# A change to a kernel

A Trainium2 kernel in raw Bass. Each change is traced through the code before it is run; then its result is given, and at the end why.

## The inputs

From the reference program:

~~~python
D_MODEL = 1024
BATCH = 1
SEQ = 512
DEPTH = 2
DEC_BATCH = 8
DEC_SEQ = 8
PAST_LEN = 512
PAGE_SIZE = 128
HEAD_DIM = 64
ML_HEADS = 4
RW_HEADS = 4
NSA_HEADS = 8
NSA_KV_HEADS = 2
NSA_GROUP = NSA_HEADS // NSA_KV_HEADS
ML_WIDTH = ML_HEADS * HEAD_DIM
RW_WIDTH = RW_HEADS * HEAD_DIM
NSA_WIDTH = NSA_HEADS * HEAD_DIM
KV_WIDTH = NSA_KV_HEADS * HEAD_DIM
MIX_WIDTH = ML_WIDTH + RW_WIDTH + NSA_WIDTH
ML_CHUNK = 64
ML_CONV = 4
ML_NORM_EPS = 1e-6
RW_LORA_W = 64
RW_LORA_A = 64
RW_LORA_G = 128
RW_GN_EPS = 64e-5
CMP_LEN = 32
CMP_STRIDE = 16
CMP_HID = 128
SEL_BLOCK = 64
SEL_TOPN = 8
WINDOW = 512
Q_BLOCK = 64
ROPE_THETA = 10000.0
D_FF = 2816
N_EXPERTS = 8
TOP_K = 2
D_EXP = 1408
RMS_EPS = 1e-6
NEG = -1e30
SEL_NEG = -1e9
FORCE_BONUS = 1e3
ML_COLS = 4 * ML_WIDTH + 2 * ML_HEADS
RW_COLS = 3 * RW_WIDTH + RW_LORA_W + RW_LORA_A + RW_LORA_G
NSA_COLS = NSA_WIDTH + 6 * KV_WIDTH + 3 * NSA_HEADS
N_IN = ML_COLS + RW_COLS + NSA_COLS
~~~

The reference program's inputs, by name, type and shape:

~~~text
x_prompt: float32 [1, 512, 1024]
x_sample: float32 [8, 8, 1024]
cache_nsa_kv: float32 [2, 40, 128, 4, 2, 64]
cache_win_kv: float32 [2, 8, 512, 2, 2, 64]
state_mlstm_C: float32 [2, 8, 4, 64, 64]
state_mlstm_n: float32 [2, 8, 4, 64]
state_mlstm_m: float32 [2, 8, 4]
state_mlstm_conv: float32 [2, 8, 3, 512]
state_rwkv_S: float32 [2, 8, 4, 64, 64]
state_rwkv_shift: float32 [2, 8, 1024]
page_table: int32 [8, 4]
norm_mix_w: float32 [2, 1024]
w_in: float32 [2, 1024, 3360]
ml_conv_w: float32 [2, 4, 512]
ml_conv_b: float32 [2, 512]
ml_b_i: float32 [2, 4]
ml_b_f: float32 [2, 4]
ml_norm_w: float32 [2, 256]
rw_mu: float32 [2, 1024]
rw_w0: float32 [2, 256]
rw_w2: float32 [2, 64, 256]
rw_a0: float32 [2, 256]
rw_a2: float32 [2, 64, 256]
rw_g2: float32 [2, 128, 256]
rw_k_k: float32 [2, 256]
rw_k_a: float32 [2, 256]
rw_r_k: float32 [2, 4, 64]
rw_ln_w: float32 [2, 256]
rw_ln_b: float32 [2, 256]
nsa_cmp_pos: float32 [2, 2, 32, 64]
nsa_cmp_w1: float32 [2, 2, 2048, 128]
nsa_cmp_w2: float32 [2, 2, 128, 64]
w_out: float32 [2, 1024, 1024]
norm_ffn_w: float32 [2, 1024]
ffn_w1: float32 [1, 1024, 2816]
ffn_w3: float32 [1, 1024, 2816]
ffn_w2: float32 [1, 2816, 1024]
moe_router: float32 [1, 1024, 8]
moe_w1: float32 [1, 8, 1024, 1408]
moe_w3: float32 [1, 8, 1024, 1408]
moe_w2: float32 [1, 8, 1408, 1024]
norm_final_w: float32 [1024]
~~~

## The kernel

This version passes the check below. Parts that the changes do not touch are left out, as marked.

~~~python
from contextlib import ExitStack
import numpy as np
import concourse.bass as bass
from concourse import mybir
F32 = mybir.dt.float32
F32R = mybir.dt.float32r
I32 = mybir.dt.int32
ALU = mybir.AluOpType
ACT = mybir.ActivationFunctionType
AX = mybir.AxisListType
P = 128
D = 1024
KD = D // P
SEQ = 512
NB = 8
TS = 8
NS_TOK = NB * TS
T = SEQ + NS_TOK
HALF = T // 2
PT = SEQ // P
TILES = [(i * P, P) for i in range(PT)] + [(SEQ, NS_TOK)]
DEPTH = 2
PAST = 512
PAGES = PAST // P
HD = 64
# ... lines 26 to 29 left out
FC = 11
NEG = -1e30
SCALE = HD ** -0.5
CQ, CK, CV, CO = 0, 2, 4, 6
CR, CWA, CRK, CRV, CG = 8, 10, 11, 13, 15
CNQ, CCK, CCV, CSK, CSV, CWK, CWV, CGATE = 16, 20, 21, 22, 23, 24, 25, 26
NCH = 27
# ... lines 37 to 121 left out
class Chain:
    def __init__(self, eng, sem):
        self.eng, self.sem, self.n = eng, sem, 0
    def __call__(self, ins, *signals):
# ... lines 126 to 128 left out
        for s in signals:
            self.eng.sem_inc(s, 1)
# ... lines 131 to 145 left out
def build(nc, A):
    with ExitStack() as ctx:
        sems = {}
        FIRST = ("mix_norm", "proj_", "w_in_", "conv_", "shift_", "f_", "exp_args", "m_rows", "rows_", "m_out", "ml_",
# ... lines 150 to 152 left out
        def S(name):
            if name not in sems:
                part = name.startswith(FIRST)
                if part or name.startswith(SECOND):
                    if used[part] == len(shared):
                        shared.append(ctx.enter_context(nc.semaphore(f"part_{len(shared)}")))
                    sems[name] = shared[used[part]]
                    used[part] += 1
                else:
                    sems[name] = ctx.enter_context(nc.semaphore(name))
            return sems[name]
# ... lines 164 to 176 left out
        cols_buf = put_at("cols_buf", NCH * T, place["cols"])
        small = put_at("small", 1400, place["small"])
        h_buf = put_at("h_buf", 5 * 2 * 256, place["h"])
        arena = put_at("arena", ARENA, place["arena"])
        page_buf = put_at("page_buf", NB * PAGES, place["page"], I32, 1)
        UNIT = FC * P
# ... lines 183 to 189 left out
        ps_buf = ctx.enter_context(nc.psum_tensor("ps_buf", [P, 8, 512], F32))
# ... lines 191 to 193 left out
        ident = tb("ident")
# ... lines 195 to 200 left out
        cols = cols_buf[:, :].rearrange("p (k t) -> p k t", t=T)
        HB = h_buf[:, :].rearrange("p (m i c) -> p m i c", m=2, i=5)
# ... lines 203 to 234 left out
        def bank(i, n=512, rows=P):
            return ps_buf[0:rows, i, 0:n]
        sync = nc.sync
# ... lines 238 to 244 stand in the diff
        rwpad = sp1.take(8, 1 + SEQ + NB * 9)
        def pad_p(pad, c, h, j, n=SEQ):
# ... lines 247 to 252 left out
        GT = sp2.take(5, P)
        qs = sp2.take(2, T)
        qmask = sp2.take(NB, NS_TOK)
        v1 = sp2.take(5, 260)
        wk = sp2.take(5, 256)
        DT = sp2.take(512)
        STb = sp2.take(512)
        Cp = sp2.take(260)
# ... lines 261 to 278 left out
        TK = tk_flat.rearrange("p (i c) -> p i c", i=5)
        XU = sp3.take(2, 256)
        S0 = sp3.take(256)
        mid = sp3.take(2, 4)
        RW_AT = (0, CR * T)
        M1 = [cols_buf[:, c:c + 1024].rearrange("p (h c) -> p h c", h=4) for c in RW_AT]
        M2 = [cols_buf[:, c + 1024:c + 2048].rearrange("p (h c) -> p h c", h=4) for c in RW_AT]
        Dm = [cols_buf[:, c + 2048:c + 2560] for c in RW_AT]
        Dt = [cols_buf[:, c + 2560:c + 3072] for c in RW_AT]
        S0s = sp3.take(2, NB, P)
        rmask = sp3.take(NB, 64)
# ... lines 290 to 294 left out
        def kr(j, i, which, n, lo=0, hi=P):
            o = 2 * TILES[i][0] + which * n
            return KR[lo:hi, j, o:o + n]
# ... lines 298 to 324 left out
        qrot = Space(cols_buf, 0, 4 * T).take(4, T)
        sp6 = Space(arena, 9 * UNIT, XL_AT)
# ... lines 327 to 333 left out
        htmp = Space(cols_buf, 2 * FC * T, NCH * T).take(2, T)
        def raw(slot, nk):
            return arena[:, slot * UNIT:slot * UNIT + nk * P]
# ... lines 337 to 346 stand in the diff
        def halves(v):
            return v.rearrange("p (a t) -> p a t", a=2)
# ... lines 349 to 353 left out
        def unit_products(slot, nk, size, xh, xl, b, before=None):
            wh = part(slot, 0, nk, size).rearrange("p (k c) -> p k c", c=P)
            wl = part(slot, 1, nk, size).rearrange("p (k c) -> p k c", c=P)
            for k in range(nk):
                if before:
                    before(k)
                for n_, (w, m) in enumerate(((wh, xh), (wh, xl), (wl, xh))):
                    f_, l_ = k == 0 and n_ == 0, k == nk - 1 and n_ == 2
# ... lines 362 to 364 left out
        def meet(eng, who):
            eng.drain().then_inc(S("phase_ended"), 1)
            meets[who] += 1
            eng.wait_ge(S("phase_ended"), 3 * meets[who])
        def norm_act(a, tag, rs, final=False):
            ac = nc.scalar
            for k in range(KD):
# ... lines 372 to 377 stand in the diff
                for k in range(KD):
                    ac.wait_ge(S(tag + "_scaled"), k + 1)
                    a(ac.copy(XH[:, k, :], ntmp[:, k % 3, :]), S(tag + "_hi"))
        def norm_pe(tag):
            for k in range(KD):
                nc.tensor.wait_ge(S(tag + "_squares"), k + 1)
                last = wide(6, tb("ones"), squares[:, k, :], k == 0, k == KD - 1)
# ... lines 385 to 400 left out
        def proj_sp(l):
            for c in range(NCH):
                if c >= 3:
                    sync.wait_ge(S("proj_split"), c - 2)
                sync.dma_start(raw(c % 3, KD), A["w_in"][l * NCH + c].rearrange("p k c -> p (k c)"))\
                    .then_inc(S(f"w_in_{c % 3}"), 16)
        def proj_hi(a, c):
# ... lines 408 to 418 stand in the diff
                if c >= 3:
                    nc.tensor.wait_ge(S("proj_out"), c - 2)
                b = 2 + 2 * (c % 3)
                unit_products(c % 2, KD, KD * P, XH, XL, b,
# ... lines 423 to 430 stand in the diff
                    proj_hi(a, c + 2)
# ... lines 432 to 434 left out
                if c < 4 or 8 <= c < 16:
                    pad, k, h = (qkpad, c, 3) if c < 4 else (rwpad, c - 8, 1)
                    a(nc.scalar.copy(pad[:, k, h:h + HALF], bank(b, HALF)))
                    a(nc.scalar.copy(pad[:, k, h + HALF:h + SEQ], bank(b + 1, rest)))
                    a(nc.scalar.copy(pad_s(pad, k, h, h), s64), S("proj_out"))
# ... lines 440 to 443 left out
                else:
                    a(nc.scalar.copy(halves(cols[:, c, :]), two(b)), S("proj_out"))
# ... lines 446 to 488 left out
        def rows_dve(v):
# ... lines 490 to 521 left out
            v(ve.tensor_tensor(til(RT), G[0:4, 0:SEQ].rearrange("p (c t) -> p c t", t=P),
                               seg12[0:4, 0, 0:4].unsqueeze(2).to_broadcast([4, 4, P]), ALU.add))
            v(ve.tensor_tensor(seg(RT), G[0:4, SEQ:T].rearrange("p (b t) -> p b t", t=TS),
                               seg12[0:4, 0, 4:12].unsqueeze(2).to_broadcast([4, NB, TS]), ALU.add), S("exp_args"))
            v(ve.tensor_copy(seg12[0:4, 2, 0:4], R[0:4, RM, P - 1:SEQ:P]))
            v(ve.tensor_copy(seg12[0:4, 2, 4:12], R[0:4, RM, SEQ + TS - 1:T:TS]), S("m_out"))
        def rows_act(a):
            ac = nc.scalar
            ac.wait_ge(S("rows_start"), 1)
            a(ac.activation(G[96:120, :], cols[64:88, CGATE, :], ACT.Sigmoid))
            ac.wait_ge(S("f_abs"), 1)
# ... lines 533 to 562 stand in the diff
                    last = pe.matmul(o, ident[0:n, 0:n], mask, start=False, stop=True)
                last.then_inc(S("ml_logd"), 1)
                for h in range(4):
                    j, f = h // 2, h % 2
                    last = pe.matmul(ps_buf[0:n, 1 + f, j * n:j * n + n], cols[64 * f:64 * f + 64, CK + j, t0:t0 + n],
                                     cols[64 * f:64 * f + 64, CQ + j, t0:t0 + n], start=True, stop=True)
# ... lines 569 to 572 left out
                else:
                    pe.wait_ge(S("ml_state"), i + 1)
                for j in range(2):
                    o = ps_buf[0:n, 3, j * 130:j * 130 + 130]
                    if i < 4:
                        pe.matmul(o, qs[:, j, t0:t0 + n], Cp[:, j * 130:j * 130 + 130], start=True, stop=False)
# ... lines 579 to 585 left out
                    for f in range(2):
                        last = pe.matmul(ps_buf[0:n, 3, j * 130 + 65 * f:j * 130 + 65 * f + 65],
                                         STb[0:n, (2 * f + j) * n:(2 * f + j) * n + n],
                                         v1[0:n, i, (2 * j + f) * 65:(2 * j + f) * 65 + 65], start=False, stop=f == 1)
                last.then_inc(S("ml_num"), 1)
                if i < 4:
                    for j in range(2):
                        last = pe.matmul(ps_buf[:, 4, j * 130:j * 130 + 130], wk[:, i, 128 * j:128 * j + 128],
                                         v1[:, i, 130 * j:130 * j + 130], start=True, stop=True)
                    last.then_inc(S("ml_add"), 1)
                else:
                    for j in range(2):
                        pe.wait_ge(S("ml_vm"), j + 1)
                        for g in range(3):
                            nb = min(3, NB - 3 * g)
                            last = pe.matmul(ps_buf[:, 4 + g, 0:nb * 130], wk[0:64, 4, 128 * j:128 * j + 128],
                                             vm[0:64, 3 * g:3 * g + nb, :], start=True, stop=True)
                        last.then_inc(S("ml_add"), 1)
        def ml_act(a):
# ... lines 605 to 611 stand in the diff
                                    bias=GT[0:n, i, h:h + 1]))
                ac.sem_inc(S("ml_D"), 1)
                if i < 4:
# ... lines 615 to 623 stand in the diff
            v(ve.tensor_copy(gates[:, 0:4, :], GT[:, 0:4, 96:120]))
            ve.wait_ge(S("ml_spread"), 1)
# ... lines 626 to 639 stand in the diff
                ve.wait_ge(S("ml_kq"), i + 1)
                ve.wait_ge(S("ml_D"), i + 1)
# ... lines 642 to 644 left out
                if i == 4:
                    ve.wait_ge(S("ml_qmask_used"), 1)
                    v(ve.tensor_tensor(qmask, qs[:, 1, SEQ:T].unsqueeze(1).to_broadcast([P, NB, NS_TOK]),
# ... lines 648 to 652 left out
                v(ve.tensor_tensor(den[0:n, 0:4], den[0:n, 0:4], GT[0:n, i, 64:68], ALU.max))
                v(ve.reciprocal(den[0:n, 4:8], den[0:n, 0:4]))
                v(ve.tensor_tensor(HB[0:n, 0, i, :].rearrange("p (h d) -> p h d", h=4), num[:, :, 0:HD],
                                   den[0:n, 4:8].unsqueeze(2).to_broadcast([n, 4, HD]), ALU.mult))
# ... lines 657 to 663 left out
                else:
# ... lines 665 to 673 left out
                    ve.sem_inc(S("ml_final"), 1)
        def rwprep_pe():
# ... lines 676 to 698 left out
            for i, (t0, n) in enumerate(TILES):
                if i >= 2:
                    pe.wait_ge(S("rw_rows_out"), i - 1)
# ... lines 702 to 707 left out
        def rwprep_act(a):
# ... lines 709 to 714 left out
            ac.sem_inc(S("rw_kk_len"), 1)
# ... lines 716 to 727 left out
            ac.sem_inc(S("rw_g_out"), 1)
# ... lines 729 to 736 left out
        def rwprep_dve(v):
# ... lines 738 to 766 left out
            ve.sem_inc(S("rw_cum"), 1)
# ... lines 768 to 792 left out
            for i, (t0, n) in enumerate(TILES):
                ve.wait_ge(S("rw_rows"), i + 1)
                b = 6 - 2 * (i % 2)
                v(ve.tensor_copy(TK[0:n, i, 0:512], ps_buf[0:n, b, 0:512]))
                v(ve.tensor_copy(TK[0:n, i, 512:768], ps_buf[0:n, b + 1, 0:256]), S("rw_rows_out"))
# ... lines 798 to 800 left out
        def rw_pe():
            pe = nc.tensor
            rounds = [0, 0]
# ... lines 804 to 811 stand in the diff
                            lo, hi = 64 * f, 64 * f + 64
                            last = pe.matmul(ps_buf[0:n, 4 * s_ + b + f, j * 2 * n:(j + 1) * 2 * n], m[lo:hi, j, t0:t0 + n],
                                             KR[lo:hi, j, 2 * t0:2 * t0 + 2 * n], start=True, stop=True)
                        last.then_inc(S(sig), 1)
                for s_, i in enumerate(group):
                    n = TILES[i][1]
                    pe.wait_ge(S("rw_D1"), i + 1)
                    for q in range(4):
                        last = pe.transpose(ps_buf[0:n, 4 * s_, q * n:q * n + n], Dt[s_][0:n, q * n:q * n + n], ident[0:n, 0:n])
                    last.then_inc(S("rw_D1T"), 1)
                n, L = TILES[group[0]][1], levels(group[0])
                for k in range(1, L):
                    for s_ in range(len(group)):
                        rounds[s_] += 1
                        pe.wait_ge(S(f"rw_level_{s_}"), rounds[s_])
                        for q in range(4):
                            last = pe.matmul(ps_buf[0:n, 4 * s_, q * n:q * n + n], M1[s_][0:n, q, 0:n],
# ... lines 829 to 841 left out
        def rw_tile_pe(i, s_):
            pe = nc.tensor
            t0, n = TILES[i]
            pe.wait_ge(S("rw_inv"), i + 1)
            if i < 4:
                pe.wait_ge(S("rw_state"), i + 1)
            else:
                pe.wait_ge(S("rw_state_in"), 16)
            for j in range(2):
                o = ps_buf[0:n, 3, P * j:P * j + P]
                if i < 4:
                    pe.matmul(o, kr(j, i, 0, n), S0[:, P * j:P * j + P], start=True, stop=False)
                else:
                    pe.wait_ge(S("rw_kmask"), j + 1)
                    for b in range(NB):
                        last = pe.matmul(o, kmask[:, b, :], S0s[:, j, b, :], start=b == 0, stop=False)
                    last.then_inc(S("rw_kmask_used"), 1)
                for f in range(2):
                    c = P * j + 64 * f
# ... lines 861 to 866 stand in the diff
                last = pe.matmul(ps_buf[0:n, 3, 256 + 64 * h:256 + 64 * h + 64], Dt[s_][0:n, q * n:q * n + n],
                                 XU[0:n, 0, 64 * h:64 * h + 64], start=True, stop=True)
            last.then_inc(S("rw_U"), 1)
# ... lines 870 to 894 stand in the diff
                    pe.wait_ge(S("rw_umask"), j + 1)
                    for g in range(2):
                        o = ps_buf[:, 2 * j + g, 0:512]
                        pe.matmul(o, TK[0:n, i, P * j:P * j + P], umask[0:n, 4 * g:4 * g + 4, :], start=True, stop=False)
# ... lines 899 to 904 stand in the diff
            rounds = [0, 0]
            for group in RW_GROUPS:
                n, L = TILES[group[0]][1], levels(group[0])
                mask = tb("rwp" if n == P else "rws", n)[:, 0:2 * n].unsqueeze(1).to_broadcast([n, 2, 2 * n])
                def lev(k):
                    return tb("lev", n)[:, P * k:P * k + n].unsqueeze(1).to_broadcast([n, 4, n])
# ... lines 911 to 916 left out
                for s_, i in enumerate(group):
                    ve.wait_ge(S("rw_prods"), i + 1)
                    masked(M1, s_, 0)
                    v(ve.tensor_tensor(q4(Dt[s_]), M1[s_][0:n, :, 0:n], lev(0), ALU.mult))
# ... lines 921 to 948 left out
                ve.sem_inc(S("rw_inv"), 1)
                if pair:
                    grow(2, Dt, 1, S("rw_inv"))
                for i in group:
                    rw_tile_dve(v, i)
        def rw_tile_dve(v, i):
            ve = nc.vector
            t0, n = TILES[i]
            def spread(dst, j, which, sig):
                v(ve.tensor_tensor(dst, kr(j, 4, which, 64).unsqueeze(1).to_broadcast([P, NB, 64]),
                                   tb("segbt").rearrange("p (b t) -> p b t", b=NB), ALU.mult), S(sig))
            if i == 4:
                spread(kmask, 0, 0, "rw_kmask")
                spread(rmask, 0, 1, "rw_rmask")
                ve.wait_ge(S("rw_kmask_used"), 1)
# ... lines 964 to 982 stand in the diff
                        ve.wait_ge(S("rw_add"), 1)
                    for m, src in ((umask, XU[0:64, 1, P * j:P * j + P]), (vmask, TK[0:64, 4, 512 + P * j:512 + P * j + P])):
                        v(ve.tensor_tensor(m[0:64], src.unsqueeze(1).to_broadcast([64, NB, P]),
                                           tb("segsb", 64).unsqueeze(2).to_broadcast([64, NB, P]), ALU.mult))
                    ve.sem_inc(S("rw_umask"), 1)
                ve.wait_ge(S("rw_add"), 2)
                for j in range(2):
                    for g in range(2):
                        w = S0s[:, j, 4 * g:4 * g + 4, :]
                        v(ve.tensor_tensor(w, w, ps_buf[:, 2 * j + g, 0:512].rearrange("p (b c) -> p b c", b=4), ALU.add))
                    v(ve.tensor_tensor(S0s[:, j], S0s[:, j], prod[:, j, 4:12].unsqueeze(2).to_broadcast([P, NB, P]), ALU.mult))
                ve.sem_inc(S("rw_final"), 1)
        def head_norm_var(v, m):
            ve = nc.vector
            hb = h_buf[:, 1280 * m:1280 * m + 1280].rearrange("p (g d) -> p g d", d=HD)
# ... lines 998 to 1000 left out
            v(ve.tensor_tensor(hb, hb, mean.unsqueeze(2).to_broadcast([P, 20, HD]), ALU.subtract))
# ... lines 1002 to 1004 left out
        def head_norm_scale(v, m):
            ve = nc.vector
            hb = h_buf[:, 1280 * m:1280 * m + 1280].rearrange("p (g d) -> p g d", d=HD)
            var = n64b[:, 20 * m:20 * m + 20]
            ve.wait_ge(S("hn_root"), m + 1)
            v(ve.reciprocal(var, var))
# ... lines 1011 to 1016 stand in the diff
                for j in range(2):
# ... lines 1018 to 1030 left out
            a(nc.scalar.activation(var, var, ACT.Sqrt), S("hn_root"))
        def hn_pe():
            pe = nc.tensor
            for m in range(2):
                pe.wait_ge(S("hn_done"), m + 1)
                for j in range(2):
                    for i, (t0, n) in enumerate(TILES):
                        b = 2 * (2 * (1 - m) + j)
                        o = ps_buf[:, b, t0:t0 + n] if i < 4 else ps_buf[:, b + 1, 0:n]
                        last = pe.transpose(o, HB[0:n, m, i, P * j:P * j + P], ident[0:n, 0:n])
                    last.then_inc(S("hn_T"), 1)
        ROPED = [(CNQ, 0), (CNQ + 1, 1), (CNQ + 2, 2), (CNQ + 3, 3), (CSK, None), (CWK, None)]
        def cmp_pe():
            pe = nc.tensor
            for r_, (c, _) in enumerate(ROPED):
# ... lines 1046 to 1050 left out
            for w, c in enumerate((CSV, CWV)):
                for i, (t0, n) in enumerate(TILES):
                    o = ps_buf[0:n, 2 * w, i * P:i * P + P] if i < 4 else ps_buf[0:n, 2 * w + 1, 0:P]
                    last = pe.transpose(o, cols[:, c, t0:t0 + n], ident)
# ... lines 1055 to 1083 left out
        def cmp_act(a):
# ... lines 1085 to 1093 left out
            ac.sem_inc(S("at_vrows_out"), 1)
# ... lines 1095 to 1102 left out
        def cmp_dve(v):
# ... lines 1104 to 1117 left out
            for j in range(2):
# ... lines 1119 to 1122 left out
                ve.sem_inc(S("cmp_in"), 1)
# ... lines 1124 to 1151 left out
        def at_pe():
            pe = nc.tensor
            def scores(u):
                i, br, g, h = UNITS[u]
                t0, n, b = P * i, width(u), u % 3
# ... lines 1157 to 1230 left out
        def at_dve(v):
            ve = nc.vector
            for s_ in range(NU + 5):
# ... lines 1234 to 1257 left out
                if ends_branch(s_ - 4):
# ... lines 1259 to 1264 left out
                    for g in range(2):
                        dst = oacc[:, i, :, 64 * g:64 * g + 64]
                        src = ps_buf[:, 5 + br, 256 * g:256 * g + 256].rearrange("p (h d) -> p h d", h=4)
# ... lines 1268 to 1273 left out
                    ve.sem_inc(S("at_acc"), 1)
# ... lines 1275 to 1280 left out
        def sa_pe():
# ... lines 1282 to 1299 left out
            def turn(u):
# ... lines 1301 to 1305 left out
                pe.transpose(ps_buf[0:64, 5, 0:P], Sb[:, u % 3, SEQ:T], ident).then_inc(S("sa_T"), 1)
# ... lines 1307 to 1377 left out
        def sa_dve(v):
# ... lines 1379 to 1423 left out
            for g in range(2):
                v(ve.tensor_tensor(osamp[:, :, 64 * g:64 * g + 64],
                                   ps_buf[:, 7, 128 * g:128 * g + 128].rearrange("p (q d) -> p q d", q=2),
                                   sgate[:, :, g, 0].unsqueeze(2).to_broadcast([P, 2, HD]), ALU.mult))
# ... lines 1428 to 1440 left out
            for q in range(2):
# ... lines 1442 to 1453 stand in the diff
                    nc.scalar.wait_ge(S("wo_x"), k - 1)
                a(nc.scalar.copy(split_v[:, k % 2, :], hmix[:, k, :]), S("wo_x_hi"))
                if k < 3:
                    wo_hi(a, k)
# ... lines 1458 to 1471 stand in the diff
                if c >= 3:
                    nc.tensor.wait_ge(S("wo_out"), c - 2)
                b = 2 * (c % 3)
                unit_products(c % 3, KD, UNIT, XH, XL, b,
# ... lines 1476 to 1544 left out
        def nk_of(u):
            return KD if u < 2 * FC else FC
        def ex_sp(e):
            for u in range(NUN):
                sync.wait_ge(S("g_raw_free"), e * NUN + (u + 1))
                src = A["w13"][e * 2 * FC + u] if u < 2 * FC else A["w2"][e * KD + (u - 2 * FC)]
                sync.dma_start(raw(u % 3, nk_of(u)), src).then_inc(S(f"g_raw_in_{u % 3}"), 16)
        def ex_act(a, e):
            ac = nc.scalar
# ... lines 1554 to 1560 stand in the diff
                    ac.wait_ge(S("g_h"), e * FC + (f + 1))
                    a(ac.activation(halves(sg[:, f % 2, :]), two(0), ACT.Silu), S("g_silu"))
# ... lines 1563 to 1569 stand in the diff
                pe.wait_ge(S("g_w_ready"), e * NUN + (u + 1))
                if u < 2 * FC:
# ... lines 1572 to 1576 left out
                    unit_products(u % 3, KD, UNIT, XH, XL, 2 * w)\
# ... lines 1578 to 1608 left out
        def iteration_ends(eng, tag):
            eng.drain().then_inc(S(tag + "_arrived"), 1)
            eng.wait_ge(S(tag + "_go"), 1)
            eng.sem_inc(S(tag + "_left"), 1)
        def clear(tag):
# ... lines 1614 to 1627 left out
            sync.sem_inc(S(tag + "_go"), 1)
# ... lines 1629 to 1642 left out
        with nc.Block() as block:
            @block.vector
            def _(eng):
# ... lines 1646 to 1649 left out
                eng.sem_inc(S("g_out_free"), FREE_OUT)
                eng.sem_inc(S("g_h"), 2)
                with eng.Fori(0, DEPTH) as l:
# ... lines 1653 to 1674 left out
                    meet(eng, "dve")
# ... lines 1676 to 1681 left out
            def _(eng):
                a = Chain(eng, S("act_chain"))
                eng.wait_ge(S("g_in"), 80)
                with eng.Fori(0, DEPTH) as l:
                    eng.wait_ge(S("small_in"), 48)
                    norm_act(a, "mix_norm", rstd)
                    proj_act(a)
                    meet(eng, "act")
                    rows_act(a)
# ... lines 1691 to 1696 stand in the diff
                    meet(eng, "act")
                    at_act(a)
                    meet(eng, "act")
                    sa_act(a)
                    meet(eng, "act")
# ... lines 1702 to 1708 stand in the diff
                    iteration_ends(eng, "layer")
                norm_act(Chain(eng, S("g_chain_act")), "g_fin", rstd, final=True)
            @block.gpsimd
            def _(eng):
# ... lines 1713 to 1718 stand in the diff
                        ex_pool(Chain(eng, S("g_chain_ex_pool")), e + 2 * l)
                        eng.sem_clear(S("g_chain_ex_pool"))
                    iteration_ends(eng, "layer")
            @block.tensor
            def _(eng):
                eng.wait_ge(S("g_in"), 80)
                eng.sem_inc(S("g_unit_done"), FREE_PARTS)
                with eng.Fori(0, DEPTH) as l:
                    norm_pe("mix_norm")
                    proj_pe()
                    meet(eng, "pe")
                    ml_pe()
                    meet(eng, "pe")
# ... lines 1732 to 1750 left out
            def _(eng):
                eng.dma_start(tab[:, :], A["tab"]).then_inc(S("g_in"), 16)
                eng.dma_start(x, A["x"]).then_inc(S("g_in"), 16)
                eng.dma_start(router, A["router"]).then_inc(S("g_in"), 16)
                eng.dma_start(nfin, A["nfin"]).then_inc(S("g_in"), 16)
                eng.dma_start(page_buf[:, :], A["pages"]).then_inc(S("g_in"), 16)
                eng.sem_inc(S("g_raw_free"), FREE_RAW)
                with eng.Fori(0, DEPTH) as l:
                    one = lambda name, k: A[name][bass.ds(k, 1)]
                    def ld(dst, name, k, sem):
                        eng.dma_start(dst, A[name][k]).then_inc(S(sem), 16)
# ... lines 1762 to 1767 left out
                    eng.dma_start(A["o_state"][l], state_out).then_inc(S("state_outs"), 16)
                    eng.wait_ge(S("phase_ended"), 3)
# ... lines 1770 to 1772 left out
                    eng.dma_start(A["o_m"][l], seg12[0:4, 2, :]).then_inc(S("ml_outs"), 16)
                    eng.wait_ge(S("ml_final"), 1)
                    eng.dma_start(A["o_Cp"][l], Cp).then_inc(S("ml_outs"), 16)
                    eng.dma_start(A["o_Cs"][l], Cs.rearrange("p j b c -> p (j b c)")).then_inc(S("ml_outs"), 16)
                    eng.wait_ge(S("phase_ended"), 6)
# ... lines 1778 to 1786 left out
                    eng.dma_start(A["o_Sp"][l], S0).then_inc(S("rw_outs"), 16)
                    eng.dma_start(A["o_Ss"][l], S0s.rearrange("p j b c -> p (j b c)")).then_inc(S("rw_outs"), 16)
# ... lines 1789 to 1793 left out
                    eng.dma_start(A["o_kv"][l], cols[:, CCK:CCK + 4, :]).then_inc(S("kv_outs"), 16)
                    eng.dma_start(A["o_wkv"][l], cols[:, CWK:CWK + 2, :]).then_inc(S("kv_outs"), 16)
                    eng.wait_ge(S("phase_ended"), 9)
                    for q in range(2):
                        for b in range(4):
                            w = l * NB + 4 * q + b
                            eng.dma_start(wkq[q][:, b, :], A["win_k"][w]).then_inc(S(f"qwin_{q}"), 16)
                            eng.dma_start(wvq[q][:, b, :, :], A["win_v"][w].rearrange("(c p) d -> p c d", p=P))\
                                .then_inc(S(f"qwin_{q}"), 16)
                    for b in range(NB):
                        for c in range(PAGES):
                            k = b * PAGES + c
                            pg = eng.value_load(page_buf[0:1, k:k + 1], min_val=0, max_val=POOL - 1)
                            eng.dma_start(skq[b // 4][:, b % 4, P * c:P * c + P],
# ... lines 1808 to 1814 stand in the diff
                    with eng.Fori(0, experts(l)) as e:
                        ex_sp(e + 2 * l)
                    clear("layer")
                for k in range(KD):
                    eng.wait_ge(S("g_fin_done"), k + 1)
                    eng.dma_start(A["o_y"][k], hmix[:, k, :]).then_inc(S("g_y"), 16)
# ... lines 1821 to 1851 left out
    cols = np.array(in_columns())
# ... lines 1853 to 1922 left out
def unpack(r):
# ... lines 1924 to 1931 left out
    Cp = r["o_Cp"].reshape(DEPTH, P, 2, 1, 130)
# ... lines 1933 to 1955 left out
def kernel(**inputs):
# ... lines 1957 to 1960 left out
    A = {}
    for name, a in arrays.items():
        A[name] = nc.dram_tensor("d_" + name, a.shape, mybir.dt.from_np(a.dtype), kind="ExternalInput").ap()
    for name, shape in OUTS.items():
        A[name] = nc.dram_tensor("d_" + name, shape, F32, kind="ExternalOutput").ap()
# ... lines 1966 to 1968 left out
~~~

## The check

Each version is built for the chip and then run in the instruction-level simulator with its race detector on. The run must end, and the outputs must be finite and agree with the reference within bounds. A version can fail by a data race, a semaphore race, a deadlock, NaN or inf, wrong values, a read of memory that it has not written, or a refusal by the build. The simulator fills memory that was never written with NaN and refuses most reads of bytes that still belong to an earlier tile.

## Change 1, to the kernel above

~~~diff
--- before.py
+++ after.py
@@ -238,7 +238,7 @@
         hsp = Space(h_buf, 0, 2560)
         rstd = hsp.take(T)
         ntmp = hsp.take(3, T)
-        squares = cols_buf[:, 0:KD * T].rearrange("p (k t) -> p k t", t=T)
+        squares = cols_buf[:, 4 * T:(4 + KD) * T].rearrange("p (k t) -> p k t", t=T)
         split_v = split_buf[:, :].rearrange("p (k t) -> p k t", t=T)
         sp1 = Space(arena, 3 * UNIT + 2 * 2 * KD * P, XL_AT)
         qkpad = sp1.take(4, 3 + SEQ + NB * 11)
@@ -337,10 +337,10 @@
         def part(slot, which, nk, size=UNIT):
             a = (2 * slot + which) * size
             return whl_buf[:, a:a + nk * P]
-        def split_hi(a, slot, rslot, nk, size, *sig):
-            a(nc.scalar.copy(part(slot, 0, nk, size), raw(rslot, nk)), *sig)
-        def split_lo(g, slot, rslot, nk, size, *sig):
-            g(nc.gpsimd.tensor_tensor(part(slot, 1, nk, size), raw(rslot, nk), part(slot, 0, nk, size).bitcast(F32),
+        def split_hi(a, slot, src, nk, size, *sig):
+            a(nc.scalar.copy(part(slot, 0, nk, size), src), *sig)
+        def split_lo(g, slot, src, nk, size, *sig):
+            g(nc.gpsimd.tensor_tensor(part(slot, 1, nk, size), src, part(slot, 0, nk, size).bitcast(F32),
                                       ALU.subtract), *sig)
         def two(b, rows=P):
             return ps_buf[0:rows, b:b + 2, 0:HALF]
@@ -372,6 +372,9 @@
                 if tag == "ffn_norm":
                     ac.wait_ge(S("wo_out"), k + 1)
                 a(ac.activation(squares[:, k, :], x[:, k, :], ACT.Square), S(tag + "_squares"))
+            if tag == "mix_norm":
+                for c in range(2):
+                    proj_hi(a, c)
             ac.wait_ge(S(tag + "_mean"), 1)
             a(ac.activation(rs, rs, ACT.Sqrt), S(tag + "_root"))
             if not final:
@@ -408,11 +411,11 @@
             nc.scalar.wait_ge(S(f"w_in_{c % 3}"), 16 * (c // 3 + 1))
             if c >= 2:
                 nc.scalar.wait_ge(S("proj_done"), c - 1)
-            split_hi(a, c % 2, c % 3, KD, KD * P, S("proj_hi"))
+            split_hi(a, c % 2, raw(c % 3, KD), KD, KD * P, S("proj_hi"))
         def proj_pool(g):
             for c in range(NCH):
                 nc.gpsimd.wait_ge(S("proj_hi"), c + 1)
-                split_lo(g, c % 2, c % 3, KD, KD * P, S("proj_split"))
+                split_lo(g, c % 2, raw(c % 3, KD), KD, KD * P, S("proj_split"))
         def proj_pe():
             for c in range(NCH):
                 nc.tensor.wait_ge(S("proj_split"), c + 1)
@@ -423,8 +426,6 @@
                               (lambda k: nc.tensor.wait_ge(S("mix_norm_done"), k + 1)) if c == 0 else None)\
                     .then_inc(S("proj_done"), 1)
         def proj_act(a):
-            for c in range(2):
-                proj_hi(a, c)
             for c in range(NCH):
                 nc.scalar.wait_ge(S("proj_done"), c + 1)
                 if c + 2 < NCH:
@@ -533,30 +534,42 @@
             a(ac.activation(R[0:4, RL, :], R[0:4, RT, :], ACT.Exp, scale=-1.0), S("f_exp"))
             ac.wait_ge(S("f_one"), 1)
             a(ac.activation(R[0:4, RL, :], R[0:4, RL, :], ACT.Ln), S("f_ln"))
+            ac.wait_ge(S("ml_clear"), 1)
+            for i, (t0, n) in enumerate(TILES):
+                ac.wait_ge(S("ml_kv"), i + 1)
+                a(ac.copy(wk[0:n, i, :], ps_buf[0:n, KV_BANK[i], 0:256]))
+                a(ac.copy(v1[0:n, i, :].rearrange("p (h d) -> p h d", h=4)[:, :, 0:HD],
+                          ps_buf[0:n, KV_BANK[i], 256:512].rearrange("p (h d) -> p h d", h=4)), S("ml_kv_out"))
             ac.wait_ge(S("exp_args"), 1)
             a(ac.activation(G[64:68, :], R[0:4, RM, :], ACT.Exp, scale=-1.0))
             a(ac.activation(R[0:4, RI, :], R[0:4, RI, :], ACT.Exp))
             a(ac.activation(seg12[0:4, 1, :], seg12[0:4, 1, :], ACT.Exp))
             a(ac.activation(G[32:36, :], R[0:4, RT, :], ACT.Exp), S("rows_done"))
+        KV_BANK = (2, 3, 4, 5, 7)
+        def ml_pool(g):
+            nc.gpsimd.wait_ge(S("phase_ended"), 3)
+            g(nc.gpsimd.memset(v1, 1.0))
+            g(nc.gpsimd.memset(Cp, 0.0))
+            g(nc.gpsimd.memset(h_buf[:, :], 0.0), S("ml_clear"))
         def ml_pe():
             pe = nc.tensor
+            for i, (t0, n) in enumerate(TILES):
+                for c in range(4):
+                    last = pe.transpose(ps_buf[0:n, KV_BANK[i], c * P:c * P + P], cols[:, CK + c, t0:t0 + n], ident)
+                last.then_inc(S("ml_kv"), 1)
             pe.wait_ge(S("rows_done"), 1)
             for i, (t0, n) in enumerate(TILES):
                 last = pe.transpose(ps_buf[0:n, i // 4, (i % 4) * P:(i % 4) * P + P], G[:, t0:t0 + n], ident)
             last.then_inc(S("ml_cols"), 1)
+            pe.wait_ge(S("ml_kv_out"), 5)
             for j in range(2):
                 wide(2 + 2 * j, pairsel(j), R[0:4, RI, :])
                 last = pe.matmul(ps_buf[:, 6, 12 * j:12 * j + 12], pairsel(j), seg12[0:4, 1, :], start=True, stop=True)
             last.then_inc(S("ml_spread"), 1)
             for i, (t0, n) in enumerate(TILES):
-                pe.wait_ge(S("ml_spread_out") if i == 0 else S("ml_kv_out"), 1 if i == 0 else i)
-                for c in range(4):
-                    last = pe.transpose(ps_buf[0:n, 7, c * P:c * P + P], cols[:, CK + c, t0:t0 + n], ident)
-                last.then_inc(S("ml_kv"), 1)
-            for i, (t0, n) in enumerate(TILES):
                 mask = tb("mlp" if n == P else "mls", n)[:, 0:n]
                 if i == 0:
-                    pe.wait_ge(S("ml_kv_out"), 5)
+                    pe.wait_ge(S("ml_spread_out"), 1)
                 for h in range(4):
                     o = ps_buf[0:n, 0, h * n:h * n + n]
                     pe.matmul(o, onehot(h, n), R[0:4, RU, t0:t0 + n], start=True, stop=False)
@@ -605,7 +618,7 @@
             ac = nc.scalar
             for i, (t0, n) in enumerate(TILES):
                 ac.wait_ge(S("ml_logd"), i + 1)
-                ac.wait_ge(S("ml_kv_out"), 5)
+                ac.wait_ge(S("ml_spread_out"), 1)
                 for h in range(4):
                     idx = (h % 2) * 2 + h // 2
                     a(ac.activation(DT[0:n, idx * n:idx * n + n], ps_buf[0:n, 0, h * n:h * n + n], ACT.Exp,
@@ -615,9 +628,8 @@
                     ac.wait_ge(S("ml_S"), i + 1)
         def ml_dve(v):
             ve = nc.vector
-            v(ve.memset(Cp, 0.0))
-            v(ve.memset(v1, 1.0))
-            v(ve.memset(h_buf[:, :], 0.0), S("ml_state"))
+            ve.wait_ge(S("ml_clear"), 1)
+            ve.sem_inc(S("ml_state"), 1)
             ve.wait_ge(S("ml_cols"), 1)
             v(ve.tensor_copy(GT[:, 0:4, :], bank(0).rearrange("p (i c) -> p i c", c=P)))
             v(ve.tensor_copy(GT[0:64, 4, :], ps_buf[0:64, 1, 0:P]))
@@ -626,14 +638,10 @@
             for j in range(2):
                 v(ve.tensor_tensor(halves(qs[:, j, :]), halves(cols[:, CQ + j, :]), two(2 + 2 * j), ALU.mult))
             v(ve.tensor_copy(decb, ps_buf[:, 6, 0:24].rearrange("p (j c) -> p j c", j=2)), S("ml_spread_out"))
+            ve.wait_ge(S("ml_kv_out"), 5)
             for i, (t0, n) in enumerate(TILES):
-                ve.wait_ge(S("ml_kv"), i + 1)
-                v(ve.tensor_tensor(wk[0:n, i, :].rearrange("p (h d) -> p h d", h=4),
-                                   ps_buf[0:n, 7, 0:256].rearrange("p (h d) -> p h d", h=4),
-                                   GT[0:n, i, 32:36].unsqueeze(2).to_broadcast([n, 4, HD]), ALU.mult))
-                v(ve.tensor_copy(v1[0:n, i, :].rearrange("p (h d) -> p h d", h=4)[:, :, 0:HD],
-                                 ps_buf[0:n, 7, 256:512].rearrange("p (h d) -> p h d", h=4)), S("ml_kv_out"))
-            for i, (t0, n) in enumerate(TILES):
+                rows_k = wk[0:n, i, :].rearrange("p (h d) -> p h d", h=4)
+                v(ve.tensor_tensor(rows_k, rows_k, GT[0:n, i, 32:36].unsqueeze(2).to_broadcast([n, 4, HD]), ALU.mult))
                 if i == 4:
                     v(ve.tensor_tensor(qmask, qs[:, 0, SEQ:T].unsqueeze(1).to_broadcast([P, NB, NS_TOK]),
                                        tb("segbt").rearrange("p (b t) -> p b t", b=NB), ALU.mult), S("ml_qmask"))
@@ -804,8 +812,11 @@
             for group in RW_GROUPS:
                 for s_, i in enumerate(group):
                     t0, n = TILES[i]
-                    if s_:
-                        pe.wait_ge(S("rw_tile" if group[0] else "rw_rows_out"), group[0] or len(TILES))
+                    if s_ and group[0]:
+                        pe.wait_ge(S("rw_tile"), group[0])
+                        pe.wait_ge(S("rw_state"), group[0] + 1)
+                    if s_ and not group[0]:
+                        pe.wait_ge(S("rw_rows_out"), len(TILES))
                     for b, m, sig in ((0, nbt, "rw_prods"), (2, kht, "rw_prods2")):
                         for h in range(4):
                             j, f = h // 2, h % 2
@@ -861,6 +872,24 @@
                     last = pe.matmul(ps_buf[0:n, 3, c:c + 64], M2[s_][0:n, 2 * f + j, 0:n], TK[0:n, i, 512 + c:512 + c + 64],
                                      start=False, stop=f == 1)
             last.then_inc(S("rw_X"), 1)
+            if i:
+                pe.wait_ge(S("rw_tile"), i)
+            for j in range(2):
+                o = ps_buf[0:n, 4 + j, 0:P]
+                if i < 4:
+                    pe.matmul(o, kr(j, i, 1, n), S0[:, P * j:P * j + P], start=True, stop=False)
+                else:
+                    pe.wait_ge(S("rw_rmask"), j + 1)
+                    for b in range(NB):
+                        last = pe.matmul(o, rmask[:, b, :], S0s[:, j, b, :], start=b == 0, stop=False)
+                    last.then_inc(S("rw_rmask_used"), 1)
+                for f in range(2):
+                    c = P * j + 64 * f
+                    pe.matmul(ps_buf[0:n, 4 + j, 64 * f:64 * f + 64], M2[s_][0:n, 2 * f + j, n:2 * n],
+                              TK[0:n, i, 512 + c:512 + c + 64], start=False, stop=False)
+                if i < 4:
+                    pe.matmul(ps_buf[:, 6 + j, 0:P], TK[0:n, i, 256 + P * j:256 + P * j + P],
+                              TK[0:n, i, 512 + P * j:512 + P * j + P], start=True, stop=False)
             pe.wait_ge(S("rw_X_out"), i + 1)
             for h in range(4):
                 q = (h % 2) * 2 + h // 2
@@ -870,25 +899,14 @@
             pe.wait_ge(S("rw_U_out"), i + 1)
             if i < 4:
                 for j in range(2):
-                    o = ps_buf[:, 7, 256 + P * j:256 + P * j + P]
-                    pe.matmul(o, TK[0:n, i, P * j:P * j + P], XU[0:n, 1, P * j:P * j + P], start=True, stop=False)
-                    pe.matmul(o, TK[0:n, i, 256 + P * j:256 + P * j + P], TK[0:n, i, 512 + P * j:512 + P * j + P],
-                              start=False, stop=True)
-            for j in range(2):
-                o = ps_buf[0:n, 7, P * j:P * j + P]
-                if i < 4:
-                    pe.matmul(o, kr(j, i, 1, n), S0[:, P * j:P * j + P], start=True, stop=False)
-                else:
-                    pe.wait_ge(S("rw_rmask"), j + 1)
-                    for b in range(NB):
-                        last = pe.matmul(o, rmask[:, b, :], S0s[:, j, b, :], start=b == 0, stop=False)
-                    last.then_inc(S("rw_rmask_used"), 1)
+                    last = pe.matmul(ps_buf[:, 6 + j, 0:P], TK[0:n, i, P * j:P * j + P],
+                                     XU[0:n, 1, P * j:P * j + P], start=False, stop=True)
+                last.then_inc(S("rw_state_add"), 1)
+            for j in range(2):
                 for f in range(2):
                     c = P * j + 64 * f
-                    pe.matmul(ps_buf[0:n, 7, c:c + 64], M1[s_][0:n, 2 * f + j, n:2 * n], XU[0:n, 1, c:c + 64],
-                              start=False, stop=False)
-                    last = pe.matmul(ps_buf[0:n, 7, c:c + 64], M2[s_][0:n, 2 * f + j, n:2 * n],
-                                     TK[0:n, i, 512 + c:512 + c + 64], start=False, stop=f == 1)
+                    last = pe.matmul(ps_buf[0:n, 4 + j, 64 * f:64 * f + 64], M1[s_][0:n, 2 * f + j, n:2 * n], XU[0:n, 1, c:c + 64],
+                                     start=False, stop=f == 1)
             last.then_inc(S("rw_y"), 1)
             if i == 4:
                 for j in range(2):
@@ -899,6 +917,10 @@
                         last = pe.matmul(o, TK[0:n, i, 256 + P * j:256 + P * j + P], vmask[0:n, 4 * g:4 * g + 4, :],
                                          start=False, stop=True)
                     last.then_inc(S("rw_add"), 1)
+        def rw_act(a):
+            for i, (t0, n) in enumerate(TILES):
+                nc.scalar.wait_ge(S("rw_y"), i + 1)
+                a(nc.scalar.copy(HB[0:n, 1, i, :].rearrange("p (j c) -> p j c", j=2), ps_buf[0:n, 4:6, 0:P]), S("rw_tile"))
         def rw_dve(v):
             ve = nc.vector
             v(ve.memset(S0, 0.0), S("rw_state"))
@@ -964,19 +986,21 @@
                 spread(kmask, 1, 0, "rw_kmask")
             ve.wait_ge(S("rw_X"), i + 1)
             v(ve.tensor_copy(XU[0:n, 0, :], ps_buf[0:n, 3, 0:256]), S("rw_X_out"))
-            ve.wait_ge(S("rw_U"), i + 1)
-            v(ve.tensor_copy(XU[0:n, 1, :], ps_buf[0:n, 3, 256:512]), S("rw_U_out"))
             if i == 4:
                 ve.wait_ge(S("rw_rmask_used"), 1)
                 spread(rmask, 1, 1, "rw_rmask")
-            ve.wait_ge(S("rw_y"), i + 1)
+            ve.wait_ge(S("rw_U"), i + 1)
+            v(ve.tensor_copy(XU[0:n, 1, :], ps_buf[0:n, 3, 256:512]), S("rw_U_out"))
             if i < 4:
-                v(ve.tensor_tensor(S0, S0, ps_buf[:, 7, 256:512], ALU.add))
+                ve.wait_ge(S("rw_state_add"), i + 1)
+                v(ve.tensor_tensor(S0.rearrange("p (j c) -> p j c", j=2), S0.rearrange("p (j c) -> p j c", j=2),
+                                   ps_buf[:, 6:8, 0:P], ALU.add))
                 for j in range(2):
                     w = S0[:, P * j:P * j + P]
                     v(ve.scalar_tensor_tensor(w, w, ups[:, j, i:i + 1], tb("onesbd"), ALU.mult, ALU.mult),
                       *([S("rw_state")] if j else []))
-            v(ve.tensor_copy(HB[0:n, 1, i, :], ps_buf[0:n, 7, 0:256]), S("rw_tile"))
+            else:
+                ve.wait_ge(S("rw_y"), 5)
             if i == 4:
                 for j in range(2):
                     if j:
@@ -1011,6 +1035,7 @@
             v(ve.tensor_tensor(hb, hb, var.unsqueeze(2).to_broadcast([P, 20, HD]), ALU.mult), S("hn_done"))
         def hn_dve(v):
             ve = nc.vector
+            ve.wait_ge(S("rw_tile"), len(TILES))
             head_norm_var(v, 1)
             head_norm_scale(v, 1)
             for m in range(2):
@@ -1442,12 +1467,14 @@
                 for h in range(4):
                     v(ve.tensor_copy(hmix[:, 4 + h, SEQ + 32 * q:SEQ + 32 * q + 32].rearrange("p (b t) -> p b t", t=TS),
                                      ps_buf[:, 6, P * q:P * q + P].rearrange("p (b i t) -> p b i t", i=4, t=TS)[:, :, h, :]))
+        def wo_raw(slot):
+            return cols_buf[:, slot * KD * P:(slot + 1) * KD * P]
         def wo_sp(l):
             for c in range(KD):
-                if c >= 3:
-                    sync.wait_ge(S("wo_split"), c - 2)
-                sync.dma_start(raw(c % 3, KD), A["w_out"][l * KD + c].rearrange("p k c -> p (k c)"))\
-                    .then_inc(S(f"w_out_{c % 3}"), 16)
+                if c >= 2:
+                    sync.wait_ge(S("wo_split"), c - 1)
+                sync.dma_start(wo_raw(c % 2), A["w_out"][l * KD + c].rearrange("p k c -> p (k c)"))\
+                    .then_inc(S(f"w_out_{c % 2}"), 16)
         def wo_act(a):
             for k in range(KD):
                 if k >= 2:
@@ -1458,14 +1485,14 @@
             for c in range(3, KD):
                 wo_hi(a, c)
         def wo_hi(a, c):
-            nc.scalar.wait_ge(S(f"w_out_{c % 3}"), 16 * (c // 3 + 1))
+            nc.scalar.wait_ge(S(f"w_out_{c % 2}"), 16 * (c // 2 + 1))
             if c >= 3:
                 nc.scalar.wait_ge(S("wo_done"), c - 2)
-            split_hi(a, c % 3, c % 3, KD, UNIT, S("wo_hi"))
+            split_hi(a, c % 3, wo_raw(c % 2), KD, UNIT, S("wo_hi"))
         def wo_pool(g):
             for c in range(KD):
                 nc.gpsimd.wait_ge(S("wo_hi"), c + 1)
-                split_lo(g, c % 3, c % 3, KD, UNIT, S("wo_split"))
+                split_lo(g, c % 3, wo_raw(c % 2), KD, UNIT, S("wo_split"))
         def wo_pe():
             for c in range(KD):
                 nc.tensor.wait_ge(S("wo_split"), c + 1)
@@ -1554,7 +1581,7 @@
             for u in range(NUN):
                 ac.wait_ge(S(f"g_raw_in_{u % 3}"), e * (16 * NUN // 3) + 16 * (u // 3 + 1))
                 ac.wait_ge(S("g_unit_done"), e * NUN + (u + 1))
-                split_hi(a, u % 3, u % 3, nk_of(u), UNIT, S("g_w_hi"))
+                split_hi(a, u % 3, raw(u % 3, nk_of(u)), nk_of(u), UNIT, S("g_w_hi"))
                 if u >= 3 and u % 2 == 1 and (u - 3) // 2 < FC:
                     f = (u - 3) // 2
                     ac.wait_ge(S("g_unit_done"), e * NUN + (2 * f + 1 + FREE_PARTS))
@@ -1563,7 +1590,7 @@
         def ex_pool(g, e):
             for u in range(NUN):
                 nc.gpsimd.wait_ge(S("g_w_hi"), e * NUN + (u + 1))
-                split_lo(g, u % 3, u % 3, nk_of(u), UNIT, S("g_w_ready"), S("g_raw_free"))
+                split_lo(g, u % 3, raw(u % 3, nk_of(u)), nk_of(u), UNIT, S("g_w_ready"), S("g_raw_free"))
         def ex_pe(e):
             pe = nc.tensor
             for u in range(NUN):
@@ -1691,6 +1718,7 @@
                     ml_act(a)
                     meet(eng, "act")
                     rwprep_act(a)
+                    rw_act(a)
                     hn_act(a, 1)
                     iteration_ends(eng, "half")
                     cmp_act(a)
@@ -1702,7 +1730,7 @@
                     wo_act(a)
                     norm_act(a, "ffn_norm", rstd)
                     rt_act(a)
-                    meet(eng, "act")
+                    eng.drain().then_inc(S("phase_ended"), 1)
                     with eng.Fori(0, experts(l)) as e:
                         ex_act(Chain(eng, S("g_chain_ex_act")), e + 2 * l)
                         eng.sem_clear(S("g_chain_ex_act"))
@@ -1713,6 +1741,7 @@
                 g = Chain(eng, S("pool_chain"))
                 with eng.Fori(0, DEPTH) as l:
                     proj_pool(g)
+                    ml_pool(g)
                     iteration_ends(eng, "half")
                     wo_pool(g)
                     with eng.Fori(0, experts(l)) as e:
@@ -1808,7 +1837,7 @@
                                           A["pages_k"][l * POOL + pg]).then_inc(S(f"qpages_{b}"), 16)
                             eng.dma_start(svq[b // 4][:, b % 4, c, :],
                                           A["pages_v"][l * POOL + pg]).then_inc(S(f"qpages_{b}"), 16)
-                    eng.wait_ge(S("phase_ended"), 15)
+                    eng.wait_ge(S("phase_ended"), 12)
                     wo_sp(l)
                     eng.wait_ge(S("state_outs"), 16)
                     eng.wait_ge(S("wo_split"), KD)
~~~

### Trace

1. Inventory, in diff order.
   - `squares` moves from `cols_buf` 0..4608 to 2304..6912 (T=576).
   - `split_hi`/`split_lo` take a source AP.
   - `proj_hi` for c=0,1 moves into `norm_act("mix_norm")`, before the mean wait.
   - K/V transposes move to the front of `ml_pe`, banks 2,3,4,5,7. ACT copies them inside `rows_act`.
   - `ml_pool` is new (v1, Cp, h_buf; `ml_clear`).
   - `ml_act` and `ml_pe` wait `ml_spread_out`. DVE scales `wk` in place.
   - `rw_pe` waits `rw_tile` and `rw_state`.
   - `rw_tile_pe` puts y in banks 4,5 and the state sum in 6,7, opened before `rw_X_out`.
   - `rw_act` is new, `rw_state_add` is new, and `hn_dve` waits `rw_tile` 5.
   - w_out is staged in `cols_buf` 0..2048, two slots, loaded at `phase_ended` 12.
   - ACT's last `meet` loses its wait.

2. Does the early `proj_hi` lock up? It waits `w_in_0`, then `w_in_1`. `proj_sp` issues c=0..2 with no wait, and neither c reaches the `c >= 2` wait. ACT has already posted all eight squares, so PE can form the sum. It closes. Squares now cover chunks 4..11. `proj_act` writes `cols` chunk 4 only after `proj_done`, and PE issues that after the matmuls reading the squares, which complete in program order.

3. K/V path. Each tile is 4*128=512 fp32 columns, one bank. PE fills bank 2, posts `ml_kv` 1, and goes on to bank 3 while ACT copies bank 2. The last tile, in bank 7, posts 5. Could `wide(2 + 2 * j, ...)` overwrite unread K/V? `pe.wait_ge(S("ml_kv_out"), 5)` precedes it. Score writes into banks 0..2 follow `ml_spread_out`, which DVE posts after the GT, qs and decb reads.

4. Is there a cycle around `ml_clear`? Pool waits `phase_ended` 3, then clears. ACT waits `ml_clear`, then `ml_kv`, which PE posts unconditionally. `exp_args` comes from DVE after `f_ln`, already posted. There is no cycle. `ml_state` is incremented after DVE waits `ml_clear`, so PE's read of Cp is ordered through DVE. Memset is ordinary Pool work in SBUF.

5. In-place `wk`: tile i is scaled before DVE's wait on `ml_kq` i+1 and the STb work. PE takes `wk` only after the numerator matmuls that use STb. The exact STb signal is left out. Whether the rows code uses h_buf or the `wk` area as scratch is also left out.

6. RW, reuse between groups. For group start 2, slot 1, PE waits `rw_tile` 2 and `rw_state` 3. The first covers ACT's reads of banks 4,5 for tiles 0 and 1. The second (initial memset 1, plus two tiles) covers DVE's reads of 6,7. Does DVE, no longer waiting `rw_y`, overwrite M1[0] while tile 0's y matmuls run? `ve.wait_ge(S("rw_prods"), i + 1)` with i=2 needs products issued by PE after those matmuls, and matmuls complete in order. S0 is updated after `rw_state_add`, behind both reads of S0. All of this closes.

7. Tile 4: DVE posts both first masks, then `kmask` j=1, copies X, waits `rw_rmask_used` 1, and spreads `rmask` j=1. PE uses rmask j=0 after posting `rw_X`, then waits `rw_rmask` 2. DVE reaches it without needing `rw_U`. No deadlock. The y read is ACT's, and `umask` work is behind `rw_y` 5.

8. RW, first pair. Group 0 has slots s_=0 and s_=1. Slot 1's products go to `4 * s_ + b + f`, banks 4..7, and its inversion rounds start at bank 4 (`ps_buf[0:n, 4 * s_, ...]`). When does DVE stop reading these banks? The printed tail is `ve.sem_inc(S("rw_inv"), 1)`, then `if pair: grow(2, Dt, 1, S("rw_inv"))`, then the tile loop. So tile 0 is released while slot 1's last growth step is still ahead of DVE.

9. PE on tile 0: `pe.wait_ge(S("rw_inv"), i + 1)` passes at 1, `rw_state` at 1. X goes to bank 3. Then `if i: pe.wait_ge(S("rw_tile"), i)` is skipped for i=0. PE immediately opens `ps_buf[0:n, 4 + j, 0:P]` and `ps_buf[:, 6 + j, 0:P]`, banks 4, 5, 6, 7, before `rw_X_out` 1. DVE posts `rw_X_out` only after `grow(2, Dt, 1, ...)`.

10. Was this covered before? The old code wrote only bank 3 until `rw_U_out`, then bank 7. `rw_U_out` follows the growth step in DVE's order, so the read of slot 1's result was finished. The change removes that cover. The body of `grow` is left out, but it completes slot 1's inverse in `Dt` and must take PE's product from PSUM. Slot 1 owns banks 4..7, and all four are now written. PE posts the product before tile 0, which does not say DVE has read it. The Trainium skill's PSUM page says a TensorE write and a VectorE read in one bank and quadrant collide, even at different columns. The same gap is possible at tile 2, where `rw_tile` 2 was already met.

11. `wo_sp` at 12: the fifth phase (sa) is still running while c=0,1 land in `cols_buf` 0..2048. `qrot` occupies 0..2304, and its sample columns for head 0 are 512..576. Does sa read `qrot`? Those lines are left out, so this remains a second risk. The slot waits hold: c=2 waits `wo_split` 1, c=7 waits 6, and `w_out_{c%2}` reaches 64 for c=6 and 7. Staging ends at 2048, below `squares` at 2304.

12. ACT without the final wait: ffn_norm waited `wo_out` 8, so PE has finished wo's weight slots before `ex_act` refills them. Other engines still see 18 increments. The expert load waits `wo_split` 8, which itself follows ACT's passing 15.

13. Weighing: steps 2 to 7 and 12 close on printed lines. Step 9 leaves PE's writes to banks 4..7 unordered with DVE's last growth step of slot 1, from the first pair of layer 0, so it is met first. It depends on the unprinted body of `grow` reading PSUM in slot 1's banks. Step 11 would be a later race of the same kind. The expected failure is a data race on a PSUM bank.

Verdict before the run: it fails with a data race (chance of passing: 27 in 100).

### Result

The version failed with a data race.

~~~text
PsumBankConflict: PSUM bank conflict (core 0): PE WRITE(ps_buf) and the earlier DVE READ(ps_buf) both use PSUM bank 6, partitions 0-31, and nothing orders them: the earlier instruction is DVE instruction #327 and engine PE is only synchronized with DVE instructions through #326.
Prior Instruction I-918 : DVE TensorTensor out=[dt.float32@cols_buf_52_set+7168:[[15552, 128], [1, 512]]] in=[dt.float32@cols_buf_52_set+7168:[[15552, 128], [1, 512]], dt.float32@ps_buf_set+3072:[[4096, 128], [1, 512]]] op=AluOpType.add  update:S[dve_chain]++1
Current Instruction I-6839 :  PE Matmult out=[dt.float32@ps_buf_set+3072:[[4096, 128], [1, 128]]] in=[dt.float32@arena_55_set+13696:[[21000, 128], [1, 128]], dt.float32@arena_55_set+13440:[[21000, 128], [1, 128]]] start_tensor_calc=True stop_tensor_calc=False tile_size=(128, 128) tile_position=(0, 0) 
~~~

## Trying a fix

Steps 8 to 10 found this. DVE #327 adds ps_buf+3072, bank 6, into cols_buf+7168, which is Dt[1] (4608+2560). PE's opening matmul for bank 6 knows DVE only through #326. The repair must make PE wait for slot 1's `rw_inv` count, at tiles 0 and 2.

~~~diff
--- before.py
+++ after.py
@@ -873,4 +873,6 @@
                                      start=False, stop=f == 1)
             last.then_inc(S("rw_X"), 1)
+            if i < 4 and s_ == 0:
+                pe.wait_ge(S("rw_inv"), i + 2)
             if i:
                 pe.wait_ge(S("rw_tile"), i)
~~~

The waits ask for `rw_inv` 2 at tile 0 and 4 at tile 2, which slot 1's `grow` posts before DVE starts the tile. The old order already needed that step before `rw_X_out`, so no cycle should arise. Tile 4 is alone and keeps its order. The main remaining risk is step 11: w_out lands in `cols_buf` 0..2048 during sa, which may still read `qrot` there. A race hidden so far would show then. Chance of passing: 72 in 100.

The patched version failed with a data race.

~~~text
PsumBankConflict: PSUM bank conflict (core 0): PE WRITE(ps_buf) and the earlier Activation READ(ps_buf) both use PSUM bank 4, partitions 0-31, and nothing orders them: the earlier instruction is Activation instruction #160 and engine PE is only synchronized with Activation instructions through #159. Two engines may not access one 2048-byte PSUM bank within the same 32-partition quadrant at the same time, reads included and whether or not their bytes overlap (here partitions 0-63 on Activation and 0-127 on PE): the bank is one single-ported RAM per partition and the hardware does not arbitrate. On trn2 the NEFF runs to completion and NRT reports TRAINIUM_NC_ERROR_TYPE_PSUM_COLLISION (NRT_EXEC_COMPLETED_WITH_ERR, code 1004), a colliding read can return corrupted data and a colliding Activation or DVE write is mostly dropped; measured for every pairing of a PE write, an Activation read or write and a DVE read or write in one block, clean across quadrants and across banks. Order the two with a semaphore wait, or put them on different banks. (neuron-cc's scheduler fences such pairs, in a 
~~~

### A second try, on top of the first

The first race is gone; another it hid now shows. ACT #160 reads bank 4 on partitions 0-63, which fits `rw_act`'s copy of tile 4 (n=64) from banks 4,5. The message is cut before the PE instruction, but it writes partitions 0-127 of bank 4. In tile 4 PE's later writes go to banks 0..3. Next in bank 4 is likely `hn_pe`: for m=0, j=0 its `b` is 4, and its transposes fill 128 partitions. It waits only `hn_done` 1, likely posted before RW ends. The old DVE copy of y stood before `rw_umask`, which PE awaits in tile 4. The change gave that read to ACT, whose `rw_tile` 5 only `hn_dve` awaits. The repair must make PE wait for `rw_tile` 5 before `hn_pe` writes; one wait there covers banks 4 and 5.

~~~diff
--- before.py
+++ after.py
@@ -1059,4 +1059,5 @@
         def hn_pe():
             pe = nc.tensor
+            pe.wait_ge(S("rw_tile"), len(TILES))
             for m in range(2):
                 pe.wait_ge(S("hn_done"), m + 1)
~~~

ACT posts `rw_tile` 5 after its copy of tile 4, and that copy needs only `rw_y` 5, which PE has issued by then, so no cycle arises. Banks 6 and 7 were last read by DVE for tile 3, before `rw_inv` 5. Banks 0 and 2 of m=1 follow `hn_done` 2. What remains is step 11: w_out reaching `cols_buf` 0..2048 during sa, plus anything in left-out lines. Chance of passing: 74 in 100.

The patched version passed the check.

The run confirms the two waits together; the patched version was not run on a chip. It is a cure: PE now writes banks 4 and 5 in `hn_pe` after ACT's copy of tile 4. The second try rested on left-out lines for when `hn_done` 1 is posted, and the run does not show that time. The second message is cut before its PE instruction, so `hn_pe` as the writer is inferred from the printed code, and the passing run agrees with it. Given up is any overlap of the m=0 transposes with that copy, and of PE's early y and state matmuls of tiles 0 and 2 with slot 1's last `grow`.

## Why change 1 failed

Before the change, `rw_U_out` protected slot 1's read, because PE wrote only bank 3 until then and DVE posts it after `grow`. The Trainium skill's PSUM page gives the deciding rule: two engines' accesses to one bank and quadrant need ordering. It also decides the second fault: a read moved to another engine loses its old engine's order, so the bank's next writer must be ordered after the new reader, by a wait of its own or through another engine. A chip is exposed too (not run): to a collision when the accesses overlap, or to overwritten data when PE's write lands before the read.

The trace in hindsight. The forecast before the first run was right, by the right cause; steps 8 to 10 decided it. Step 10's assumption that the unprinted `grow` reads PSUM in slot 1's banks is confirmed for bank 6. Its tile 2 case follows from the code, but no run tested it alone.

Step 13 is false in "steps 2 to 7 and 12 close on printed lines": step 5 itself leaves the STb signal and the scratch use to lines left out.

Step 11's doubt about w_out staging is in the patched version unchanged, and the check found no race there.

One place was missed by the trace. Step 7 notes that "The y read is ACT's" but does not follow banks 4 and 5 to their next writer, `hn_pe` for m=0. The second run showed the race on bank 4, and the wait for `rw_tile` in `hn_pe` ended it.

To carry over. When matmuls are hoisted above a wait or moved to other PSUM banks, or a read is moved to another engine, list for each bank concerned the last access, read or write, by every other engine, including those for the paired slot. Then find the wait that covers it on every trip: an `if i:` guard skips one on the first, and on a later trip the count may already be met, as at tile 2. Do the same for the next phase's first writer of those banks.
